# A change to a kernel

A Trainium2 kernel in Tile. Each change is traced through the code before it is run; then its result is given, and at the end why.

## The inputs

From the reference program:

~~~python
D_MODEL = 2048
BATCH = 1
SEQ = 256
DEPTH = 1
ATT_PATTERNS = ((128, 1), (512, 4), (2048, 16))
N_GROUPS_A = len(ATT_PATTERNS)
HEADS_PER_GROUP = 8
HEAD_DIM = 64
N_HEADS_A = N_GROUPS_A * HEADS_PER_GROUP
QKV_WIDTH_A = N_HEADS_A * HEAD_DIM
WIDTH_A = HEADS_PER_GROUP * HEAD_DIM
ATT_BLOCK = 128
N_REL_BUCKETS = 32
REL_MAX_DIST = 2048
NEG_INF = -1e30
CHUNK = 128
WIDTH_B = 768
N_GROUPS_B = 6
GROUP_B = WIDTH_B // N_GROUPS_B
WIDTH_C = 768
SSM_GROUP = 16
N_GROUPS_C = WIDTH_C // SSM_GROUP
SSM_STATE = 64
DT_MIN = 1e-3
DT_MAX = 1e-1
N_BRANCH = 3
D_FF = -(-8 * D_MODEL // (3 * 256)) * 256
ALPHA = (2 * DEPTH) ** 0.25
BETA = (8 * DEPTH) ** -0.25
IN_SPLIT = (QKV_WIDTH_A, QKV_WIDTH_A, QKV_WIDTH_A, 2 * WIDTH_B, WIDTH_C, N_BRANCH * D_MODEL)
IN_COLS = sum(IN_SPLIT)
kernel_name = 'hybrid_dilated_attn_gmlp_s5_deepnorm'
_first_inputs = setup_inputs
_narrow_inputs = setup_inputs
~~~

The reference program's inputs, by name, type and shape:

~~~text
x: float32 [1, 256, 2048]
w_in: float32 [1, 2048, 13056]
b_in: float32 [1, 13056]
rel_bias: float32 [32, 24]
sgu_ln_g: float32 [1, 768]
sgu_ln_b: float32 [1, 768]
w_s: float32 [1, 6, 128, 128]
b_s: float32 [1, 6, 128]
lam_re: float32 [1, 48, 64]
lam_im: float32 [1, 48, 64]
log_dt: float32 [1, 48]
b_re: float32 [1, 48, 64, 16]
b_im: float32 [1, 48, 64, 16]
c_re: float32 [1, 48, 16, 64]
c_im: float32 [1, 48, 16, 64]
d_skip: float32 [1, 768]
w_glu: float32 [1, 768, 768]
b_glu: float32 [1, 768]
w_pa: float32 [1, 512, 2048]
w_pb: float32 [1, 768, 2048]
w_pc: float32 [1, 768, 2048]
w_o: float32 [1, 2048, 2048]
ln1_g: float32 [1, 2048]
ln1_b: float32 [1, 2048]
w_ffn_in: float32 [1, 2048, 11264]
w_ffn_out: float32 [1, 5632, 2048]
ln2_g: float32 [1, 2048]
ln2_b: float32 [1, 2048]
~~~

## The kernel

This version passes the check below. Parts that the changes do not touch are left out, as marked.

~~~python
import math
from contextlib import ExitStack
import numpy as np
import concourse.bass as bass
import concourse.tile as tile
from concourse import mybir
from concourse._compat import with_exitstack
F32 = mybir.dt.float32
F32R = mybir.dt.float32r
I32 = mybir.dt.int32
AF = mybir.ActivationFunctionType
ALU = mybir.AluOpType
D = 2048
S = 256
H = 8
KD = D // 128
# ... lines 17 to 20 left out
L_TAB = 13 * 127
NJ = 24
C_UC, C_Q, C_K, C_G2, C_ZU, C_G01, C_GLU, C_DS = 0, 6, 18, 30, 46, 52, 84, 90
@with_exitstack
def hybrid_layer(ctx: ExitStack, tc: tile.TileContext, d: dict, out: bass.AP):
    nc = tc.nc
    const = ctx.enter_context(tc.tile_pool(name="const", bufs=1))
    sb = ctx.enter_context(tc.tile_pool(name="sb", bufs=1))
    psp = ctx.enter_context(tc.tile_pool(name="psp", bufs=1, space=bass.MemoryType.PSUM))
    dram = ctx.enter_context(tc.tile_pool(name="dram", bufs=1, space=bass.MemoryType.DRAM))
# ... lines 31 to 38 stand in the diff
        if n <= 256:
            t = sb.tile([128, 256], F32, tag="t1", bufs=6, name="tmp1")
        else:
            t = sb.tile([128, 512], F32, tag="t2", bufs=6, name="tmp2")
        return t[:, :n]
    def s6(shape, dt, name):
        return sb.tile(shape, dt, tag="s6", bufs=11, name=name)
    def copy_split(hi, lo, src, scale=1.0):
        A.activation(hi, src, AF.Copy, scale=scale)
        if scale == 1.0:
            V.tensor_tensor(lo, src, hi.bitcast(F32), op=ALU.subtract)
        else:
            V.scalar_tensor_tensor(lo, src, scale, hi.bitcast(F32), op0=ALU.mult, op1=ALU.subtract)
    class Unit:
        def __init__(self, src, k, n, mm, post=None, before=None, uses=1, home=None, fence=False,
                     role=None, pair=None):
            self.src, self.k, self.n = src, k, n
            self.role, self.pair = role, pair
            self.mm, self.post, self.before = mm, post, before
            self.uses, self.home, self.fence = uses, home, fence
    units = []
# ... lines 60 to 68 left out
    def wide(srcs, kk, act, post, before=None, st=None, only=None):
        st = {} if st is None else st
        total = kk * len(srcs)
        def mk(u):
            def mm(h, l):
                if u == 0:
                    st["ps"] = bank()
                wide_mm(st["ps"], h, l, act, u * kk, range(kk), total)
            return mm
        for u, src in enumerate(srcs):
            if only is None or u == only:
                last = u == len(srcs) - 1
                units.append(Unit(src, kk, 128, mk(u), (lambda: post(st["ps"])) if last else None,
                                  before if u == 0 else None))
# ... lines 83 to 93 left out
    def quad(items, act):
        sts = [{} for _ in items]
        held = []
        def mm(h, l):
            held.append((h, l))
            if len(held) == 4:
                for q in range(2):
                    for e in range(4):
                        if q == 0:
                            sts[e]["ps"] = bank()
                        wide_mm(sts[e]["ps"], *held[e], act, 0, range(4 * q, 4 * q + 4), 16)
        for i, (srcs, post) in enumerate(items):
            units.append(Unit(srcs[0], 8, 128, mm, uses=4 if i == 3 else 0, fence=True))
        for i, (srcs, post) in enumerate(items):
            wide(srcs, 8, act, post, st=sts[i], only=1)
    def quad_tiles(items, act, homes, hook):
        held = []
        def mm(h, l):
            held.append((h, l))
# ... lines 113 to 115 left out
            for t in range(2):
                for q, e in [(q, e) for q in range(2 + 2 * (1 - t)) for e in range(4)] + (
                        [(q, e) for e in range(4) for q in (2, 3)] if t else []):
                    hook(t, q, e)
                    if t == q == 0:
                        ps[e] = bank()
# ... lines 122 to 126 left out
        for half in range(2):
            for i, (srcs, post) in enumerate(items):
                units.append(Unit(srcs[half], 8, 128, mm, uses=0, home=None if half else homes[i], fence=True))
# ... lines 130 to 138 left out
    def tall(srcs, kk, n, act, post, before=None, late=None, homes=()):
        st = {}
        total = kk * len(srcs)
        first_held = len(srcs) - HL_BUFS - len(homes) if late else len(srcs)
        held = []
        def mk(u):
            def mm(h, l):
                if u == 0:
                    st["ps"] = [bank(), bank()]
                if u < first_held:
                    for t in range(2):
                        tall_mm(st["ps"][t], h, l, act, u * kk, kk, n, t, total)
                    return
                held.append((h, l))
                if u == len(srcs) - 1:
                    for t in range(2):
                        for i, (hh, ll) in enumerate(held):
                            tall_mm(st["ps"][t], hh, ll, act, (first_held + i) * kk, kk, n, t, total)
                            late(t, i)
                        post(st["ps"], t)
            return mm
        for u, src in enumerate(srcs):
            last = u == len(srcs) - 1
            units.append(Unit(src, kk, n, mk(u), (lambda: post(st["ps"])) if last and not late else None,
                              before if u == 0 else None,
# ... lines 164 to 166 left out
    def spawn(gen, rate=1, first=False):
        tasks.append((gen, rate, first))
        return gen
    def step_tasks(first):
        for it in list(tasks):
            for _ in range(it[1] if it[2] == first else 0):
                try:
                    next(it[0])
# ... lines 175 to 178 left out
    def later(fn, wait=1):
        deferred.append([fn, wait])
# ... lines 181 to 187 left out
    def finish(g):
        for it in list(tasks):
            if it[0] is g:
                for _ in g:
                    pass
                tasks.remove(it)
    with tc.manual_schedule():
        xT = sb.tile([128, KD, 512], F32R, tag="t32", bufs=1, name="xT")
        raws, hl, rest = {}, {}, {}
        def raw_tile():
            return sb.tile([128, 1024], F32, tag="raw", bufs=RAW_BUFS, name="raw")
        def load(n):
# ... lines 200 to 213 stand in the diff
            raws[n] = r
        def split_h(n):
            u = units[n]
            m = u.k * u.n
            if u.home:
                h, l = u.home()
# ... lines 220 to 252 stand in the diff
            while True:
                m = pos["h"]
                if m < pos["load"] and seq[m][1] < pos["n"] + 1 + ahead and (
                        units[seq[m][0]].home or pos["live"] < HL_BUFS):
                    split_h(seq[m][0])
                    pos["h"] += 1
                    pos["live"] += 0 if units[seq[m][0]].home else 1
                elif not top_up():
                    break
        def top_up():
# ... lines 263 to 272 stand in the diff
            return False
        def remainders(n=99):
            while pos["l"] < pos["h"] and n:
                n -= 1
                split_l(pos["seq"][pos["l"]][0])
                pos["l"] += 1
                top_up()
        s5 = {}
        bcol = const.tile([128, 96], F32, name="bcol")
        ident = const.tile([128, 128], F32, name="ident")
# ... lines 283 to 288 left out
        def add_bias(ps, col, dst, scale=1.0):
            t = tmp(256)
            A.activation(t, ps[:, 256:512], AF.Identity, bias=bcol[:, col:col + 1], scale=scale)
# ... lines 292 to 295 left out
        big = {}
        def post_uc(c):
            def post(ps):
                if c == 0:
                    big["uT"] = s6([128, 6, 256], F32, "uT")
                add_bias(ps, C_UC + c, big["uT"][:, c, :])
                if c == 5:
                    spawn(s5_block(0))
                    spawn(tables())
            return post
        def post_qk(nm, c, col, scale):
            def post(ps):
                if c % 6 == 0:
                    big[nm, c // 6] = s6([128, 6, 256], F32, f"{nm}{c // 6}")
                add_bias(ps, col + c, big[nm, c // 6][:, c % 6, :], scale)
            return post
        def load_row(nm, g, n):
            def before():
                big["row"] = tmp(n)
                nc.sync.dma_start(big["row"], d[nm][g * n:(g + 1) * n].partition_broadcast(128))
            return before
        def post_v(g):
            def post(ps):
                bv = big["row"]
                for t in range(2):
                    if g == 0:
                        big["v", t] = s6([128, 1536], F32, f"v{t}")
                    V.tensor_tensor(big["v", t][:, g * 512:(g + 1) * 512], ps[t], bv, op=ALU.add)
                if g == 2:
                    marks["att"] = spawn(attention(), first=True)
# ... lines 326 to 334 left out
        def post_zv(g):
            def post(ps):
                for t in range(2):
                    A.activation(z0v(t)[:, g * 384:(g + 1) * 384], ps[t][:, :384], AF.Copy)
                if g == 1:
                    finish(marks["att"])
                    marks["gmlp"] = spawn(gmlp())
            return post
        def s5_setup():
            P = s5["P"]
            PI = s5["i"]
            keep = const.tile([128, 3, NJ, 2], F32, name="s5keep")
            bm = s6([128, 2, NJ, 32], F32, "bm")
            bb = s6([128, 2, NJ, 32], F32, "bb")
            tmpb = s6([128, 2, NJ, 32], F32, "bbt")
# ... lines 350 to 352 left out
            lr, li, ldt = P[:, 0, :], P[:, 1, :], P[:, 2, :]
            def new():
                return P[:, free.pop(), :]
            pt = new()
            def ts(o, a, s1, s2, op0, op1=None):
                if op1 is None:
                    G.tensor_scalar(o, a, s1, None, op0=op0)
                else:
                    G.tensor_scalar(o, a, s1, s2, op0=op0, op1=op1)
            def tt(o, a, b, op):
                G.tensor_tensor(o, a, b, op=op)
            def stt(o, a, s, b, op0, op1):
                ts(pt, a, s, None, op0)
                tt(o, pt, b, op1)
            MAGIC = 12582912.0
            def exp(x):
# ... lines 369 to 371 left out
                ts(k, k, MAGIC, None, ALU.subtract)
# ... lines 373 to 375 left out
                for c in (1.0 / 120, 1.0 / 24, 1.0 / 6, 0.5, 1.0, 1.0):
                    tt(p, p, r, ALU.mult)
                    ts(p, p, c, None, ALU.add)
                ts(PI, k, 126.0, 8388608.0, ALU.add, ALU.mult)
                tt(p, p, PI.bitcast(F32), ALU.mult)
# ... lines 381 to 384 left out
            tt(th, li, dt, ALU.mult)
            ts(k, th, 1.0 / (2 * math.pi), MAGIC, ALU.mult, ALU.add)
            ts(k, k, MAGIC, None, ALU.subtract)
# ... lines 388 to 391 left out
            tt(q, r, r, ALU.mult)
            tt(x, lr, dt, ALU.mult)
            mag = exp(x)
            n2, t, cr, ci = new(), new(), new(), new()
            tt(n2, lr, lr, ALU.mult)
            tt(t, li, li, ALU.mult)
            tt(n2, n2, t, ALU.add)
            for _ in range(8):
                yield
# ... lines 401 to 408 left out
            for _ in range(4):
                yield
# ... lines 411 to 415 left out
            tt(ai, mag, sn, ALU.mult)
            ts(ai, ai, 2.0, None, ALU.mult)
            ts(m1, mag, 1.0, None, ALU.subtract)
            tt(ar1, mag, cm, ALU.mult)
            for ri in range(2):
                tt(keep[:, 0, :, ri], mag, ar1, ALU.add)
            tt(ar1, ar1, m1, ALU.add)
            ts(keep[:, 1, :, 0], ai, -1.0, None, ALU.mult)
            ts(keep[:, 1, :, 1], ai, 1.0, None, ALU.mult)
            tt(cr, ar1, lr, ALU.mult)
            tt(t, ai, li, ALU.mult)
            tt(cr, cr, t, ALU.add)
            tt(cr, cr, n2, ALU.mult)
            tt(ci, ai, lr, ALU.mult)
            tt(t, ar1, li, ALU.mult)
            tt(ci, ci, t, ALU.subtract)
            tt(ci, ci, n2, ALU.mult)
            s5["cm"] = s6([128, 2, NJ, 32], F32, "cm")
# ... lines 434 to 436 left out
            for p, m, op in ((0, 1, ALU.subtract), (1, 0, ALU.add)):
                G.tensor_tensor(bb[:, p], bm[:, p], crb, op=ALU.mult)
                G.tensor_tensor(tmpb[:, p], bm[:, m], cib, op=ALU.mult)
                G.tensor_tensor(bb[:, p], bb[:, p], tmpb[:, p], op=op)
            for _ in range(5):
                yield
            bbT = s6([128, 6, 2, 128], F32, "bbT")
            for c3 in range(3):
                ps = bank("sd")
# ... lines 446 to 450 left out
                A.activation(bbT[:, c3 * 2:c3 * 2 + 2].rearrange("p a b c -> p (a b c)"), ps, AF.Copy)
            s5["bbT"] = bbT
        def s5_block(b):
            if b == 0:
                while any(it[0] is marks["s5"] for it in tasks):
                    yield
                cm = s5["cm"]
                A.activation(cm[:, 1].rearrange("p j h -> p (j h)"), cm[:, 1].rearrange("p j h -> p (j h)"),
                             AF.Copy, scale=-1.0)
# ... lines 460 to 463 left out
            for cp in range(3):
                for j2 in range(2):
                    jjs = (2 * j2, 2 * j2 + 1)
                    pq = {jj: bank("sd") for jj in jjs}
# ... lines 468 to 476 left out
                    for jj in jjs:
                        A.activation(Xq[:, 2 * cp:2 * cp + 2, jj],
                                     pq[jj].rearrange("p (c r t) -> p c r t", c=2, r=2), AF.Copy)
                    yield
            t1 = sb.tile([128, NJ, 2], F32, tag="sc", bufs=2, name="t1")
            t2 = sb.tile([128, NJ, 2], F32, tag="sc", bufs=2, name="t2")
# ... lines 483 to 485 left out
            for t in range(128):
# ... lines 487 to 493 left out
                G.tensor_tensor(t1, keep[:, 0], prev, op=ALU.mult)
                G.tensor_tensor(t2, keep[:, 1], prev[:, :, ::-1], op=ALU.mult)
                G.tensor_tensor(cur, cur, t1, op=ALU.add)
                G.tensor_tensor(cur, cur, t2, op=ALU.add)
            if b == 0:
                G.tensor_copy(st, X[:, :, :, col(127)])
        def s5_out(b):
            uT, X, cm = big["uT"], s5["X"], s5["cm"]
            for c in range(6):
                ps = bank("sd")
# ... lines 504 to 511 left out
                yield
            if b == 0:
                spawn(s5_block(1))
            else:
                for c in range(6):
                    if c % 3 == 0:
                        big["yc", c // 3] = s6([128, 3, 512], F32R, f"yc{c // 3}")
                    y = big["yc", c // 3][:, c % 3, :]
                    if c == 0:
                        for i in range(2):
                            A.activation(uT[:, 3 * i:3 * i + 3, :], uT[:, 3 * i:3 * i + 3, :], AF.Gelu_apprx_tanh)
                        yield
                    copy_split(y[:, 0:256], y[:, 256:512], uT[:, c, :])
                    yield
# ... lines 526 to 529 left out
        def post_glu(c):
            def post(ps):
                if c % 3 == 0:
                    big["yc2", c // 3] = s6([128, 3, 512], F32R, f"yc2{c // 3}")
                if c == 0:
                    big["gs"] = s6([128, 6, 256], F32, "gs")
# ... lines 536 to 538 left out
                def rest():
                    V.scalar_tensor_tensor(s, s, 1.0, big["uT"][:, c, :], op0=ALU.add, op1=ALU.mult)
                    later(lambda: copy_split(y[:, 0:256], y[:, 256:512], s, 0.5), 0)
                def tanh():
                    A.activation(s, s, AF.Tanh, scale=0.5)
                    later(rest, 0)
                later(tanh)
            return post
        def tables():
# ... lines 548 to 550 left out
            tb = s6([8, 12, 127], F32, "tb")
            tb2 = tmp(127)[0:8]
            oh = s6([33, 1524], F32, "oh")
            nc.sync.dma_start(oh, d["oh"][:, 0:1524])
            oh2 = tmp(127)[0:33]
            nc.sync.dma_start(oh2, d["oh"][:, 1524:1651])
            for _ in range(5):
                yield
            for blk in range(4):
                ps = bank("sd")
# ... lines 561 to 576 left out
            for _ in range(4):
                yield
            for h2 in range(4):
                nc.sync.dma_start(s2[2 * h2:2 * h2 + 2].rearrange("h p l -> p h l"),
                                  s1[2 * h2:2 * h2 + 2].unsqueeze(0).to_broadcast([64, 2, L_TAB]))
                yield
            big["tab"] = s2
        def load_bias(h, t):
            bt = tmp()
# ... lines 586 to 594 left out
        def attention():
            order = [(hp, e) for hp in range(4) for e in range(2)]
            big["ya"] = [s6([128, 2, 512], F32R, f"ya{i}") for i in range(2)]
            nxt = [load_bias(0, t) for t in range(2)]
            yield
            pT = [[big["z0"][:, 12 + 2 * t:14 + 2 * t, :].rearrange("p a b -> p (a b)") for t in range(2)], None]
            def values(hp):
                ya = bank("sd")
# ... lines 603 to 612 left out
                copy_split(y[:, 0:256], y[:, 256:512], ya[:, 0:256])
            for n, (hp, e) in enumerate(order):
# ... lines 615 to 621 left out
                lg = [bank("sd"), bank("sd")]
# ... lines 623 to 632 left out
                yield
                pn = [tmp(256), tmp(256)]
                sm = [sb.tile([128, 4], F32, tag="sm", bufs=4, name="sm") for _ in range(2)]
                for t in range(2):
                    V.tensor_tensor_reduce(p[t], lg[t], p[t], -1.0, 3.0e38, ALU.add, ALU.min, sm[t][:, 0:1])
                    A.activation(p[t], p[t], AF.Exp, bias=sm[t][:, 0:1], scale=-1.0, accum_out=sm[t][:, 1:2])
# ... lines 639 to 644 left out
                yield
                pt = [bank("sd"), bank("sd")]
# ... lines 647 to 650 left out
                if e == 1:
                    pT[1] = [tmp(), tmp()]
                for t in range(2):
                    A.activation(pT[e][t], pt[t], AF.Copy)
                yield
            values(3)
        def gmlp():
            row = [tmp(384) for _ in range(2)]
            big["gm"] = s6([128, 2, 768], F32, "gm")
            mask = tmp()
# ... lines 661 to 663 left out
            for i, nm in enumerate(("sgu_g", "sgu_b")):
                nc.sync.dma_start(big["gm"][:, i, :], d[nm].partition_broadcast(128))
            nc.sync.dma_start(mask, d["mask"])
            def load_w(g):
                wms.append(tmp())
# ... lines 669 to 671 left out
            yield
            big["zu"] = s6([128, 6, 256], F32, "zu")
            zv = big["zv"] = s6([128, 2, 768], F32, "zv")
            for t in range(2):
# ... lines 676 to 678 left out
                yield
            for t in range(2):
                A.activation(zv[:, t, :], z0v(t), AF.Gelu_apprx_tanh)
# ... lines 682 to 684 left out
            for i in range(2):
                A.activation(big["zu"][:, 3 * i:3 * i + 3, :], big["z0"][:, 3 * i:3 * i + 3, :], AF.Gelu_apprx_tanh)
            yield
            for t in range(2):
# ... lines 689 to 691 left out
                yield
            rstd(mv[:, :, 1], rs, 2)
            yield
            for t in range(2):
                V.tensor_scalar(zv[:, t, :], zv[:, t, :], mv[:, t, 0:1], rs[:, t:t + 1],
                                op0=ALU.subtract, op1=ALU.mult)
                yield
            gm = big["gm"]
            for t in range(2):
                V.tensor_tensor(zv[:, t, :], zv[:, t, :], gm[:, 0, :], op=ALU.mult)
                yield
                V.tensor_tensor(zv[:, t, :], zv[:, t, :], gm[:, 1, :], op=ALU.add)
                yield
            bs = s6([128, 6, 256], F32, "bs")
# ... lines 706 to 710 left out
            for g in range(2):
                mask_w(g)
                yield
            for g in range(6):
# ... lines 715 to 717 left out
                ps = bank("sd")
# ... lines 719 to 721 left out
                yield
                if g % 3 == 0:
                    big["yb", g // 3] = s6([128, 3, 512], F32R, f"yb{g // 3}")
# ... lines 725 to 728 left out
                yield
                y = big["yb", g // 3][:, g % 3, :]
                copy_split(y[:, 0:256], y[:, 256:512], bs[:, g, :])
        eps = const.tile([128, 2], F32, name="eps")
        for i in range(2):
            G.memset(eps[:, i:i + 1], (EPS, 4 * EPS)[i])
        def rstd(var, out, n, i=0, fill=None):
            w = sb.tile([128, 4, 2], F32, tag="nw", bufs=2, name="nw")
            v, r, t, y = (w[:, i, :n] for i in range(4))
            A.activation(r, var, AF.Sqrt, bias=eps[:, i:i + 1])
# ... lines 739 to 753 left out
        def post_gate(f, b):
            def post(ps):
                if (f, b) == (0, 0):
                    big["gx"] = s6([128, 6, 256], F32, "gx")
                if b == 2 and f % 6 == 0:
                    big["g2", f // 6] = s6([128, 6, 256], F32, f"g2{f // 6}")
                s = gate(f, b)
                add_bias(ps, (C_G2 + f) if b == 2 else C_G01 + 2 * f + b, s)
                later(lambda: A.activation(s, s, AF.Tanh, scale=0.5))
# ... lines 763 to 769 left out
        def p_unit(f, b, before=None):
            k0, k1 = ((0, 4), (4, 10), (10, 16))[b]
            st = {}
            def mm(h, l):
                st["ps"] = o = bank()[:, 0:256]
# ... lines 775 to 780 left out
            def post():
                if (f, b) == (0, 0):
                    big["mab"] = sb.tile([128, 16, 256], F32, tag="t16", bufs=1, name="mab")
                if b == 2 and f % 3 == 0:
                    big["m", f // 3] = s6([128, 3, 512], F32R, f"m{f // 3}")
                g, m = gate(f, b), big["mab"][:, f, :]
                V.scalar_tensor_tensor(g if b else m, g, 1.0, st["ps"], op0=ALU.add, op1=ALU.mult)
                if b:
                    (G if b == 2 else V).tensor_tensor(m, m, g, op=ALU.add)
                if b == 2:
                    y = big["m", f // 3][:, f % 3, :]
                    later(lambda: copy_split(y[:, 0:256], y[:, 256:512], m))
            units.append(Unit(d["w_p"][f, :, k0:k1, :].rearrange("p k c -> p (k c)"), k1 - k0, 128, mm, post, before))
# ... lines 794 to 800 left out
        def load_res(g):
            def before():
# ... lines 803 to 806 left out
                big["x"] = [tmp(), tmp()]
                for t in range(2):
                    nc.sync.dma_start(big["x"][t], d["x_tok"][t * 128:(t + 1) * 128, g * 512:(g + 1) * 512])
            return before
        def post_o(g):
            def post(ps, t=None):
                for e in range(2) if t is None else [t]:
                    residual(g, ps[e], e, big["x"][e], zcols(e, g), 2 * ALPHA)
                if t is not None:
                    norm_stats(t, 1, lambda: ln1_norm(V, t, 0, 0))
                    ln1_norm(V, t, 0, 1)
                    for e, c in ((G, 1), (V, 2), (G, 3)) if t == 0 else ((G, 2),):
                        ln1_norm(e, t, c)
            return post
        def late_o(t, i):
# ... lines 822 to 825 left out
            if t and i > 2:
                split_h(pos["seq"][pos["h"]][0])
                pos["h"] += 1
                pos["live"] += 1
# ... lines 830 to 834 left out
        def norm(eng, t, z, wg, wb_, part=None):
            mv = big["mv", t]
            if eng is V:
                if part != 1:
                    big["u"] = tmp()[:, :z.shape[1]]
                    V.scalar_tensor_tensor(big["u"], z, mv[:, 0:1], wg, op0=ALU.subtract, op1=ALU.mult)
                if part != 0:
                    V.scalar_tensor_tensor(z, big["u"], mv[:, 2:3], wb_, op0=ALU.mult, op1=ALU.add)
            else:
                A.activation(z, z, AF.Identity, scale=mv[:, 2:3], bias=mv[:, 3:4])
                G.tensor_tensor(z, z, wg, op=ALU.mult)
                G.tensor_tensor(z, z, wb_, op=ALU.add)
        def ln1_load():
            big["ln1"] = [s6([128, 3, 512], F32, "ln1") for _ in range(3)]
            for i, nm in enumerate(("ln1_g", "ln1_b")):
# ... lines 850 to 856 left out
        def ln1_turn(t, c):
            ps = bank("sd")
# ... lines 859 to 861 left out
        def ln1_split(t, c):
            y = big["x1T"][:, c * 4:c * 4 + 4, :]
            copy_split(y[:, :, t * 128:(t + 1) * 128], y[:, :, 256 + t * 128:256 + (t + 1) * 128],
                       big["turn", t, c].rearrange("p (k t) -> p k t", k=4))
        def ln1_hook(t, q, e):
# ... lines 867 to 872 left out
            elif (t, q, e) == (0, 3, 0):
                turn(1, 0)
                ln1_norm(G, 1, 3)
                remainders(2)
            elif (t, q, e) == (1, 0, 2):
                turn(1, 1)
                remainders(1)
            elif (t, q, e) == (1, 1, 0):
                turn(1, 2)
                remainders()
            elif (t, q, e) == (1, 1, 3):
                turn(1, 3)
            elif (t, q) == (2, 0):
                pos["live"] -= 1
# ... lines 887 to 889 left out
        def home_x1(i):
            def home():
                if i == 0:
                    big["x1T"] = sb.tile([128, KD, 512], F32R, tag="t32", bufs=1, name="x1T")
                w = big["x1T"][:, 4 * i + 4:4 * i + 8, :].rearrange("p k t -> p (k t)")
# ... lines 895 to 908 left out
        def home_s6():
            return s6([128, 1024], F32R, "preh"), s6([128, 1024], F32R, "prel")
        def act_x1(k):
            return big["x1T"][:, k, :]
        def h_tile(f):
# ... lines 914 to 918 left out
            if ("h", i) not in big:
                big["h", i] = s6([128, 3, 512], F32R, f"h{i}")
# ... lines 921 to 923 left out
        def sum_halves(ps):
            s = tmp(256)
            A.activation(s, ps[:, 256:512], AF.Copy)
            V.tensor_tensor(s, ps[:, 0:256], s, op=ALU.add)
            return s
        def post_f1(f, up):
            def post(ps):
                s = sum_halves(ps)
                if not up:
                    w = tmp(256)
                    A.activation(w, s, AF.Tanh, scale=0.5)
                    V.scalar_tensor_tensor(w, w, 1.0, s, op0=ALU.add, op1=ALU.mult)
                    big["silu"] = w
                else:
                    w = big["silu"]
                    V.tensor_tensor(w, w, s, op=ALU.mult)
                    y = h_tile(f)
                    copy_split(y[:, 0:256], y[:, 256:512], w, 0.5)
            return post
        def first_sums():
            big["zd"] = dram.tile([128, 2, D], F32, name="zd")
            for t in range(2):
# ... lines 946 to 973 stand in the diff
        def act_s(s, i):
            a = big["S"][:, s, i, :]
            return a[:, 0:128], a[:, 128:256]
        def three(ps, a, h, l, start, stop):
            T.matmul(ps, lhsT=a[0], rhs=h, start=start, stop=False)
            T.matmul(ps, lhsT=a[1], rhs=h, start=False, stop=False)
# ... lines 980 to 1032 stand in the diff
                for n, m in ((6, 3), (5, 8)):
                    V.tensor_tensor(c[n], P[m], c[n], op=ALU.add)
                def rest(t):
# ... lines 1036 to 1067 stand in the diff
                    h_tile(f)
                    y = big["h0"][:, f:f + n] if f < 12 else big["h", (f - 12) // 3][:, f % 3:f % 3 + n]
# ... lines 1070 to 1077 stand in the diff
                    big["st"] = sb.tile([128, 2, 4, 6], F32, tag="lnst", bufs=1, name="lnst")
                for e in range(2) if t is None else [t]:
                    residual(g, ps[e], e, zcols(e, g), zcols(e, g), ALPHA)
                if t is not None:
                    norm_stats(t, 0, lambda: ln2_norm(V, t, 0, 512, 0))
                    ln2_norm(V, t, 0, 512, 1)
                    ln2_norm(V, t, 0, 512, 2)
                    if t == 0:
                        for e, c in ((G, 512), (V, 1024), (G, 1536)):
                            ln2_norm(e, t, c, 512)
                    else:
                        for c in (1536, 1792):
                            norm(G, t, big["z"][:, t, c:c + 256], *(big["ln2"][:, i, c:c + 256] for i in range(2)))
                        for e, c, n in ((V, 512, 512), (G, 1536, 256), (V, 1024, 512), (G, 1792, 256)):
                            ln2_norm(e, t, c, n, None if e is V else 2)
            return post
        def ln2_load():
            big["z"] = sb.tile([128, 2, D], F32, tag="t16", bufs=1, name="z")
# ... lines 1096 to 1101 stand in the diff
        def ln2_norm(eng, t, c, n, part=None):
            w, z = big["ln2"], big["z"][:, t, c:c + n]
            if part != 2:
                norm(eng, t, z, w[:, 0, c:c + n], w[:, 1, c:c + n], part)
            if part is None or part == 2:
                orows = out.rearrange("(i r) c -> r i c", r=4)
                for r in range(2):
                    nc.sync.dma_start(orows[2 * t + r, :, c:c + n], z[64 * r:64 * r + 64])
        quad([(wb(c), post_uc(c)) for c in range(4)], actx)
        for c in range(4, 6):
            wide(wb(c), 8, actx, post_uc(c))
        for c in range(12):
            wide(wb(6 + c), 8, actx, post_qk("q", c, C_Q, 0.125))
        for c in range(12):
            wide(wb(18 + c), 8, actx, post_qk("k", c, C_K, 1.0))
        for g in range(3):
            tall([d["w_v"][g, i].rearrange("p k c -> p (k c)") for i in range(8)], 2, 512, actx, post_v(g),
                 before=load_row("b_v", g, 512))
        for c in range(6):
            wide(wb(46 + c), 8, actx, post_zu(c), before=before_z if c == 0 else None)
        for g in range(2):
            tall([d["w_zv"][g, i].rearrange("p k c -> p (k c)") for i in range(8)], 2, 384, actx, post_zv(g))
        def gates(f, b):
            wide(wb(30 + f if b == 2 else 52 + 2 * f + b), 8, actx, post_gate(f, b))
        def glu(c):
            wide([d["w_glu"][c].rearrange("p k c -> p (k c)")], 6, act_yc, post_glu(c),
                 before=(lambda: finish(marks["y1"])) if c == 0 else None)
        marks["a"] = len(units)
# ... lines 1130 to 1139 left out
        marks["glu"] = len(units)
# ... lines 1141 to 1146 left out
        for g in range(4):
            if g == 0:
                marks["o"] = len(units)
            tall([d["w_o"][g, i].rearrange("p k c -> p (k c)") for i in range(8)], 2, 512, act_m, post_o(g),
                 before=load_res(g), late=late_o if g == 3 else None,
                 homes=[home_x1(i) for i in range(3)] if g == 3 else ())
        f1 = []
        marks["f1"] = len(units)
        for f in range(NF):
            for up in range(2):
                f1.append(([d["w_f1"][2 * f + up, :, u * 8:(u + 1) * 8, :].rearrange("p k c -> p (k c)")
                            for u in range(2)], post_f1(f, up)))
        quad_tiles(f1[:4], act_x1, [home_x24(i) for i in range(3)] + [home_s6], ln1_hook)
        for i, (srcs, post) in enumerate(f1):
            if 4 <= i < 8 * FIRST:
                wide(srcs, 8, act_x1, post, before=first_sums if i == 4 else None)
        for g in range(FIRST, LAST + 1):
# ... lines 1164 to 1170 stand in the diff
                 homes=[home_h(i) for i in range(3)] if g == 3 else ())
        Y0, Y1 = marks["a"] - 4, marks["glu"] - 7
        x_raw = sb.tile([128, KD, 256], F32, tag="t16", bufs=1, name="x_raw")
        def load_x(k0, k1):
            nc.sync.dma_start(x_raw[:, k0:k1, :], d["xT"][:, k0:k1, :])
        def split_x(k0, k1):
            y = xT[:, k0:k1, :]
            copy_split(y[:, :, 0:256], y[:, :, 256:512], x_raw[:, k0:k1, :])
        first_w = [[raw_tile()] + [sb.tile([128, 1024], F32R, tag=nm, bufs=HL_BUFS, name=nm) for nm in ("wh", "wl")]
                   for _ in range(4)]
        def load_w4(e, q):
            cs = slice(512 * q, 512 * q + 512)
            nc.sync.dma_start(first_w[e][0][:, cs], units[e].src[:, cs])
        def split_w4(e, q):
            r, h, l = (a[:, 512 * q:512 * q + 512] for a in first_w[e])
            copy_split(h, l, r)
            hl[e] = first_w[e][1:]
        s5["P"] = sb.tile([128, 40, NJ], F32, tag="x24", bufs=1, name="s5p")
        nc.gpsimd.dma_start(s5["P"][:, 0:3, :], d["s5p"])
# ... lines 1190 to 1201 left out
        G.tensor_scalar(bcol[:, C_Q:C_Q + 12], bcol[:, C_Q:C_Q + 12], 0.125, None, op0=ALU.mult)
# ... lines 1203 to 1205 left out
        for e in range(1, 4):
            split_w4(e, 0)
        split_x(4, 8)
        for e in range(4):
            split_w4(e, 1)
        split_x(8, 12)
        split_x(12, 16)
        seq = [(m, m) for m in range(len(units))]
        first = marks["f1"]
        seq = seq[:first] + seq[first + 4:]
# ... lines 1216 to 1222 stand in the diff
        for n, u in enumerate(units):
            pos["n"] = n
            if not u.fence:
                advance(AHEAD)
            if not u.fence and (n not in hl or n in raws or u.uses != 1):
                remainders()
            if u.before:
                u.before()
            u.mm(*hl.pop(n))
            pos["live"] -= u.uses
            if n == Y0:
                spawn(s5_out(0), 3)
            if n == Y1:
                marks["y1"] = spawn(s5_out(1), 2)
# ... lines 1237 to 1241 left out
            if not u.fence and not (n + 1 < len(units) and units[n + 1].fence):
                remainders()
_OUT = (S, D)
# ... lines 1245 to 1267 left out
def _lay_out(inp):
# ... lines 1269 to 1272 left out
    o["xT"] = x.T.reshape(KD, 128, S).transpose(1, 0, 2)
# ... lines 1274 to 1327 left out
def kernel(**inputs):
# ... lines 1329 to 1339 left out
    return r.results[0]["out_0_dram"].reshape(1, S, D)
~~~

## The check

Each version is built for the chip and then run in the instruction-level simulator with its race detector on. The run must end, and the outputs must be finite and agree with the reference within bounds. A version can fail by a data race, a semaphore race, a deadlock, NaN or inf, wrong values, a read of memory that it has not written, or a refusal by the build. The simulator fills memory that was never written with NaN and refuses most reads of bytes that still belong to an earlier tile. Tile gives a tile its slot at its first write; tiles of one tag take their slots in the order in which the code first writes them, while other ready work may be reordered; a deadlock over slots is found when the kernel is built.

## Change 1, to the kernel above

~~~diff
--- before.py
+++ after.py
@@ -31,8 +31,9 @@
     V, A, G, T = nc.vector, nc.scalar, nc.gpsimd, nc.tensor
     RAW_BUFS, HL_BUFS, AHEAD = 4, 4, 4
     PAD = 80
-    SP = 4
-    FIRST, LAST = 1, 9
+    PAIRS = (3, 4)
+    SP = len(PAIRS)
+    FIRST, LAST = 1, 10
     def bank(tag="mm"):
         return psp.tile([128, 512], F32, tag=tag, bufs=4, name=f"ps_{tag}")
     def tmp(n=512):
@@ -200,14 +201,9 @@
             u = units[n]
             if u.role in ("t1", "tt"):
                 return
-            if u.role == "g":
-                r = u.pair["g"] = s6([128, 1536], F32, "gt")
-                pos["g"] += 1
-            else:
-                r = raw_tile()
-                pos["raw"] += 1
-            if u.role == "u":
-                u.pair["u"] = r
+            r = raw_tile()
+            if u.role:
+                u.pair[u.role] = r
             dst = r[:, :u.k * u.n]
             nc.sync.dma_start(dst if len(u.src.shape) == 2 else dst.rearrange("p (f c) -> p f c", f=u.src.shape[1]),
                               u.src)
@@ -220,33 +216,32 @@
             else:
                 h = sb.tile([128, 1024], F32R, tag="wh", bufs=HL_BUFS, name="wh")
                 l = sb.tile([128, 1024], F32R, tag="wl", bufs=HL_BUFS, name="wl")
-            if u.role == "g":
+            if u.role == "g" and "t" not in u.pair:
                 combine(u.pair)
             elif u.role == "t1":
-                raws[n] = u.pair["g"][:, 1024:1536]
+                raws[n] = u.pair["t"][:, 0:512]
             elif u.role == "tt":
-                raws[n] = u.pair["t"]
+                raws[n] = u.pair["t"][:, 512:1536]
+                if u.pair["next"]:
+                    combine(u.pair["next"])
             A.activation(h[:, :m], raws[n][:, :m], AF.Copy)
             hl[n] = rest[n] = (h, l)
         def combine(p):
-            p["t"] = s6([128, 1024], F32, "tt")
+            p["t"] = s6([128, 1536], F32, "tt")
             b = [p[e][:, 0:1024].rearrange("p (f k c) -> p k f c", f=4, k=2) for e in "gu"]
             b11, b21, b12, b22 = b[0][:, 0], b[0][:, 1], b[1][:, 0], b[1][:, 1]
-            t1, t2, t4 = (a.rearrange("p (f c) -> p f c", f=4)
-                          for a in (p["g"][:, 1024:1536], p["t"][:, 0:512], p["t"][:, 512:1024]))
-            G.tensor_tensor(t1, b12, b11, op=ALU.subtract)
-            G.tensor_tensor(b12, b22, b12, op=ALU.subtract)
-            G.tensor_tensor(t2, b12, b11, op=ALU.add)
-            G.tensor_tensor(t4, b21, t2, op=ALU.subtract)
+            t1, t2, t4 = (p["t"][:, 512 * i:512 * i + 512].rearrange("p (f c) -> p f c", f=4) for i in range(3))
+            V.tensor_tensor(t1, b12, b11, op=ALU.subtract)
+            V.tensor_tensor(b12, b22, b12, op=ALU.subtract)
+            V.tensor_tensor(t2, b12, b11, op=ALU.add)
+            V.tensor_tensor(t4, b21, t2, op=ALU.subtract)
         def split_l(n):
             u = units[n]
             m = u.k * u.n
             h, l = rest.pop(n)
             V.tensor_tensor(l[:, :m], raws.pop(n)[:, :m], h[:, :m].bitcast(F32), op=ALU.subtract)
-            if u.role in (None, "u"):
+            if u.role not in ("t1", "tt"):
                 pos["raw"] -= 1
-            elif u.role == "tt":
-                pos["g"] -= 1
         pos = {}
         def advance(ahead):
             seq = pos["seq"]
@@ -263,10 +258,10 @@
             seq = pos["seq"]
             if pos["load"] < len(seq):
                 u = units[seq[pos["load"]][0]]
-                if u.role == "g" and pos["g"] >= u.pair["ahead"] or u.role in (None, "u") and pos["raw"] >= RAW_BUFS:
-                    return False
-                if u.role in ("t1", "tt") and pos["load"] - pos["l"] > 16:
-                    return False
+                if u.role not in ("t1", "tt"):
+                    if pos["raw"] >= RAW_BUFS:
+                        return False
+                    pos["raw"] += 1
                 load(seq[pos["load"]][0])
                 pos["load"] += 1
                 return True
@@ -946,28 +941,24 @@
                 nc.sync.dma_start(big["zd"][:, t, :], big["z"][:, t, :])
             spawn(sums())
         def sums():
-            srs = []
-            for j in range(SP // 2):
-                xr = s6([128, 4, 256], F32, "xr")
-                x = big["x1T"][:, 4 * j:4 * j + 4, :].bitcast(F32)
-                G.tensor_tensor(xr, x[:, :, 0:256], x[:, :, 256:512], op=ALU.add)
-                sr = s6([128, 4, 2, 128], F32, "sr")
-                a = xr.rearrange("p (i k) (t c) -> p k t i c", k=2, t=2)
-                a11, a21, a12, a22 = a[:, 0, 0], a[:, 0, 1], a[:, 1, 0], a[:, 1, 1]
-                G.tensor_tensor(sr[:, 0], a21, a22, op=ALU.add)
-                G.tensor_tensor(sr[:, 1], sr[:, 0], a11, op=ALU.subtract)
-                G.tensor_tensor(sr[:, 2], a11, a21, op=ALU.subtract)
-                G.tensor_tensor(sr[:, 3], a12, sr[:, 1], op=ALU.subtract)
-                srs.append(sr)
-            for _ in range(3):
-                yield
+            xr = s6([128, 4, 256], F32, "xr")
+            x = big["x1T"][:, 2 * PAIRS[0]:2 * PAIRS[0] + 4, :].bitcast(F32)
+            V.tensor_tensor(xr, x[:, :, 0:256], x[:, :, 256:512], op=ALU.add)
+            yield
+            sr = s6([128, 4, 2, 128], F32, "sr")
+            a = xr.rearrange("p (i k) (t c) -> p k t i c", k=2, t=2)
+            a11, a21, a12, a22 = a[:, 0, 0], a[:, 0, 1], a[:, 1, 0], a[:, 1, 1]
+            V.tensor_tensor(sr[:, 0], a21, a22, op=ALU.add)
+            V.tensor_tensor(sr[:, 1], sr[:, 0], a11, op=ALU.subtract)
+            V.tensor_tensor(sr[:, 2], a11, a21, op=ALU.subtract)
+            V.tensor_tensor(sr[:, 3], a12, sr[:, 1], op=ALU.subtract)
+            yield
             big["S"] = sb.tile([128, 4, SP, 256], F32R, tag="t16", bufs=1, name="S")
-            for j in range(SP // 2):
-                o = big["S"][:, :, 2 * j:2 * j + 2, :]
-                for s in range(4):
-                    copy_split(o[:, s, :, 0:128], o[:, s, :, 128:256], srs[j][:, s])
-                    if s % 2:
-                        yield
+            for s in range(4):
+                o = big["S"][:, s]
+                copy_split(o[:, :, 0:128], o[:, :, 128:256], sr[:, s])
+                if s % 2:
+                    yield
         def act2(t, k):
             a = big["x1T"][:, k, :]
             return a[:, t * 128:(t + 1) * 128], a[:, 256 + t * 128:256 + (t + 1) * 128]
@@ -980,53 +971,51 @@
             T.matmul(ps, lhsT=a[0], rhs=l, start=False, stop=stop)
         def seven(g):
             P = {}
+            tags = ("mm", "sd") if g % 2 == 0 else ("sd", "mm")
             def cols(w, j):
                 return w.rearrange("p (f k c) -> p k f c", f=4, k=2)[:, j]
-            def prod(n, a, h, l, i):
-                if i == 0 and n not in P:
-                    P[n] = bank("sd" if n in (1, 5, 6, 7) else "mm")
-                three(P[n], a, h, l, i == 0, n in (1, 5, 6, 7) and i == SP - 1)
+            def prod(n, a, h, l, start, stop):
+                if n not in P:
+                    P[n] = bank(tags[n in (1, 5, 6, 7)])
+                three(P[n], a, h, l, start, stop)
             def mk(role, i):
                 def mm(h, l):
+                    z = 2 * PAIRS[i]
+                    ends = i == 0, i == SP - 1
                     if role == "g":
-                        prod(1, act2(0, 2 * i), cols(h, 0), cols(l, 0), i)
-                        prod(2, act2(0, 2 * i + 1), cols(h, 1), cols(l, 1), i)
+                        prod(1, act2(0, z), cols(h, 0), cols(l, 0), *ends)
+                        prod(2, act2(0, z + 1), cols(h, 1), cols(l, 1), False, False)
                     elif role == "u":
-                        prod(7, act_s(2, i), cols(h, 0), cols(l, 0), i)
-                        prod(3, act_s(3, i), cols(h, 1), cols(l, 1), i)
+                        prod(7, act_s(2, i), cols(h, 0), cols(l, 0), *ends)
+                        prod(3, act_s(3, i), cols(h, 1), cols(l, 1), False, False)
                     elif role == "t1":
-                        prod(5, act_s(0, i), h[:, 0:512], l[:, 0:512], i)
+                        prod(5, act_s(0, i), h[:, 0:512], l[:, 0:512], *ends)
                     else:
-                        prod(6, act_s(1, i), h[:, 0:512], l[:, 0:512], i)
-                        prod(4, act2(1, 2 * i + 1), h[:, 512:1024], l[:, 512:1024], i)
+                        prod(6, act_s(1, i), h[:, 0:512], l[:, 0:512], *ends)
+                        prod(4, act2(1, z + 1), h[:, 512:1024], l[:, 512:1024], False, False)
                 return mm
             def mk8(up, i):
                 def mm(h, l):
                     for t in range(2):
-                        n = ((2, 4), (3, 8))[up][t]
-                        if n == 8 and i == SP:
-                            P[8] = bank("mm")
                         for j in range(2):
-                            three(P[n], act2(t, 2 * i + j), cols(h, j), cols(l, j),
-                                  n == 8 and (i, j) == (SP, 0), (i, j) == (7, 1))
+                            prod(((2, 4), (3, 8))[up][t], act2(t, 2 * i + j), cols(h, j), cols(l, j),
+                                 (i, j) == (0, 0), (i, j) == (7, 1))
                 return mm
             def begin():
                 if g > FIRST:
                     spawn(turns(g - 1))
             def evict():
-                c = P["c"] = {n: tmp() for n in (1, 7, 5, 6)}
-                for n in (1, 7, 5, 6):
-                    A.activation(c[n], P[n], AF.Copy)
-                G.tensor_tensor(c[6], c[1], c[6], op=ALU.add)
-                G.tensor_tensor(c[7], c[6], c[7], op=ALU.add)
-                G.tensor_tensor(c[6], c[6], c[5], op=ALU.add)
-                G.tensor_tensor(c[5], c[7], c[5], op=ALU.add)
+                c = P["c"] = {n: tmp() for n in (1, 7, 6, 5)}
+                A.activation(c[1], P[1], AF.Copy)
+                V.tensor_tensor(c[6], P[6], c[1], op=ALU.add)
+                V.tensor_tensor(c[7], P[7], c[6], op=ALU.add)
+                V.tensor_tensor(c[6], P[5], c[6], op=ALU.add)
+                V.tensor_tensor(c[5], P[5], c[7], op=ALU.add)
             def gates_():
                 c = P["c"]
-                for n, m in ((1, 2), (7, 4)):
+                P["w"] = [tmp(), tmp()]
+                for t, (n, m) in enumerate(((1, 2), (7, 4))):
                     V.tensor_tensor(c[n], P[m], c[n], op=ALU.add)
-                P["w"] = [tmp(), tmp()]
-                for t, n in enumerate((1, 7)):
                     A.activation(P["w"][t], c[n], AF.Tanh, scale=0.5)
             def ups():
                 c = P["c"]
@@ -1036,32 +1025,36 @@
                     w, a, b = P["w"][t], c[(1, 7)[t]], c[(6, 5)[t]]
                     V.scalar_tensor_tensor(w, w, 1.0, a, op0=ALU.add, op1=ALU.mult)
                     V.tensor_tensor(w, w, b, op=ALU.mult)
-                rest(0)
-                later(lambda: rest(1), 0)
+                    if t == 0:
+                        later(lambda: rest(1), 0)
+                later(lambda: rest(0), 0)
                 big["w", g] = P["w"]
             src = [d["w_f1"][8 * g + up:8 * g + 8:2].rearrange("f p k c -> p f k c") for up in range(2)]
+            pairs = [{} for _ in PAIRS]
+            for i, p in enumerate(pairs):
+                p["next"] = pairs[i + 1] if i + 1 < SP else None
             for i in range(8):
                 s = [a[:, :, 2 * i:2 * i + 2, :].rearrange("p f k c -> p f (k c)") for a in src]
-                if i < SP:
-                    pair = {"ahead": 3 if g < 9 else 2}
-                    units.append(Unit(s[0], 8, 128, mk("g", i), role="g", pair=pair,
+                if i in PAIRS:
+                    e = PAIRS.index(i)
+                    pair = pairs[e]
+                    units.append(Unit(s[0], 8, 128, mk("g", e), role="g", pair=pair))
+                    units.append(Unit(s[1], 8, 128, mk("u", e), role="u", pair=pair))
+                    units.append(Unit(None, 4, 128, mk("t1", e), role="t1", pair=pair))
+                    units.append(Unit(None, 8, 128, mk("tt", e), role="tt", pair=pair,
+                                      post=evict if e == SP - 1 else None))
+                else:
+                    units.append(Unit(s[0], 8, 128, mk8(0, i), post=gates_ if i == 7 else None,
                                       before=begin if i == 0 else None))
-                    units.append(Unit(s[1], 8, 128, mk("u", i), role="u", pair=pair))
-                    units.append(Unit(None, 4, 128, mk("t1", i), role="t1", pair=pair))
-                    units.append(Unit(None, 8, 128, mk("tt", i), role="tt", pair=pair,
-                                      post=evict if i == SP - 1 else None))
-                else:
-                    units.append(Unit(s[0], 8, 128, mk8(0, i), post=gates_ if i == 7 else None))
                     units.append(Unit(s[1], 8, 128, mk8(1, i), post=ups if i == 7 else None))
         def turns(g):
-            tag = "mm" if g < LAST else "sd"
-            for _ in range(6 if g < LAST else 2):
+            tag = "mm" if g % 2 == 0 and g < LAST else "sd"
+            for _ in range(3):
                 yield
             for t in range(2):
                 ps = bank(tag)
                 for f in range(4):
                     T.transpose(ps[:, f * 128:(f + 1) * 128], big["w", g][t][:, f * 128:(f + 1) * 128], ident)
-                yield
                 f = 4 * g
                 while f < 4 * g + 4:
                     n = min(4 * g + 4, 12 if f < 12 else f + 3 - f % 3) - f
@@ -1070,8 +1063,7 @@
                     copy_split(y[:, :, t * 128:(t + 1) * 128], y[:, :, 256 + t * 128:256 + (t + 1) * 128],
                                ps.rearrange("p (f c) -> p f c", f=4)[:, f - 4 * g:f - 4 * g + n], 0.5)
                     f += n
-                for _ in range(3 if g < LAST else 1):
-                    yield
+                yield
         def post_f2(g):
             def post(ps, t=None):
                 if (g, t) == (0, None):
@@ -1096,6 +1088,7 @@
             for t in range(2):
                 nc.sync.dma_start(big["z"][:, t, :], big["zd"][:, t, :])
             w = sb.tile([128, 2, D], F32, tag="t32", bufs=1, name="ln2w")
+            spawn(turns(LAST))
             for i, nm in enumerate(("ln2_g", "ln2_b")):
                 nc.sync.dma_start(w[:, i, :], d[nm].partition_broadcast(128))
             big["ln2"] = w
@@ -1164,7 +1157,7 @@
             seven(g)
         for i, (srcs, post) in enumerate(f1):
             if i >= 8 * LAST + 8:
-                wide(srcs, 8, act_x1, post, before=(lambda: spawn(turns(LAST))) if i == 8 * LAST + 8 else None)
+                wide(srcs, 8, act_x1, post)
         for g in range(4):
             tall([d["w_f2"][g, i].rearrange("p k c -> p (k c)") for i in range(22)], 2, 512, act_h, post_f2(g),
                  before=ln2_load if g == 0 else None, late=(lambda t, i: None) if g == 3 else None,
@@ -1216,7 +1209,7 @@
         for i in range(4):
             at = marks["o"] + 10 + 4 * i
             seq.insert(at + i, (first + i, at))
-        pos.update(load=4, h=4, l=4, live=4, raw=0, g=0, seq=seq)
+        pos.update(load=4, h=4, l=4, live=4, raw=0, seq=seq)
         while top_up():
             pass
         marks["s5"] = spawn(s5_setup())
~~~

### Trace

1. The hunks, in order.
- Constants: `PAIRS = (3, 4)`, `SP` 4 to 2, `LAST` 9 to 10.
- `load`: role "g" moves from an `s6` tile to `raw_tile()`.
- `split_h`, `combine`: `p["t"]` becomes `s6([128, 1536])` holding t1, t2, t4; ops move from G to V; the next pair is combined early at "tt".
- `split_l`, `top_up`: `pos["g"]` goes, and `pos["raw"]` is counted in `top_up`.
- `sums`: one `xr`, one `sr`, x1T slices 6:10, `S` of `[128, 4, 2, 256]` on tag "t16".
- `seven`: PSUM tags "mm" and "sd" alternate with g; start/stop flags are rearranged.
- `evict`, `gates_`, `ups`: V reads PSUM directly; `rest(0)` is deferred.
- Unit list: pairs at i = 3, 4, `begin` on the `mk8(0, 0)` unit.
- `turns`: tag by parity, 3 yields first, fewer yields later.
- `ln2_load` spawns `turns(LAST)`; the old spawn goes; `g=0` leaves `pos`.

2. Does any f1 item remain after `seven(10)`? `D_FF` = ceil(16384/768)·256 = 22·256 = 5632 = 44·128, which agrees with 22 w_f2 units of k = 2. So `f1` has 88 items, and `i >= 8 * LAST + 8` = 88 selects none. `src` for g = 10 slices `80+up:88:2`, four entries, in bounds. The w_f2 `tall` follows `seven(10)` directly.

3. Raw slots. "g" and "u" units now take `raw_tile()`, 1024 columns, and `u.k * u.n` = 8·128 = 1024 fits. `top_up` adds 1 for every role except t1/tt, and `split_l` takes 1 off for the same roles, so at most 4 are live. `combine` needs g and u loaded. Does `split_h` of "g0" find `p["u"]`? `advance` calls `split_h` only when `pos["h"] < pos["load"]`; earlier raws are freed by `split_l`, each followed by `top_up()`, and the window holds four raws, so u0 is loaded by then on a steady run. Lines 1237 to 1241 are left out.

4. Early combine: `if u.pair["next"]: combine(u.pair["next"])` at "tt0". Order is g0, u0, t1_0, tt0, g1, u1. t1 and tt loads take no raw slot, and `load` returns at once for them. With `HL_BUFS` = 4, splitting tt0 needs the units before g0 consumed, so the live raws are at most g0, u0, g1, u1: four. Both g1 and u1 exist. At `split_h` of g1, `"t" not in u.pair` is false, so no second combine runs. The in-place `b12 = b22 - b12` precedes the split of u1, as "u" needs.

5. Slices of `p["t"]`: t1 is columns 0:512, read by "t1" with m = 4·128 = 512; "tt" reads 512:1536, so h[:, 0:512] is t2 and h[:, 512:1024] is t4, matching `prod(6, ...)` and `prod(4, ...)`. 1536·4 = 6 KiB equals the existing `s6` size (`v{t}`).

6. `sums`: `x1T[:, 6:10]` rearranged `(i k)` gives i = 0 to chunks 6, 7 and i = 1 to 8, 9; `mk` uses `z = 2 * PAIRS[i]` = 6, 8. `o[:, :, 0:128]` is `[128, 2, 128]`, as is `sr[:, s]`. `big["S"]` is set after two yields and filled after four steps; spawned at f1 item 4, it has several `wide` units plus six `mk8` units before `act_s` is first read.

7. Accumulation flags. P2, P4 start at `mk8(0, 0)`, j = 0, and P3, P8 at `mk8(1, 0)`; all stop at (7, 1). Inside the pairs P2, P3, P4 get `False, False`, a middle of an open group. P1, P7, P5, P6 start at e = 0, stop at e = 1. P8 gets only non-pair chunks; C22 for the pair chunks comes from `c[5]`. Every bank holds one group, so the warning in the Trainium skill's "PSUM — Partial Sum Buffer" about a second `first_mm` clearing a bank does not apply here.

8. `evict` algebra: c6 = P6 + P1; c7 = P7 + c6; c6 = P5 + c6; c5 = P5 + c7. These equal the old values. Each op has one PSUM input, the limit that the same page gives for VectorE. First writes go c1, c6, c7, c5 on tag "t2".

9. PSUM slots, 4 per tag. `tags[False]` holds P2, P4, P3, P8; `tags[True]` holds P1, P7, P5, P6.
- g = 1: main on "sd", products on "mm". No `turns`.
- g = 2: main on "mm", free since `evict` of g = 1. `turns(1)` uses "sd", freed by `gates_` and `ups` of g = 1; it runs on steps 4 and 5, before unit 7 opens P1, and each bank is released by its `copy_split`.
- g = 3: main on "sd"; `turns(2)` and the products on "mm", freed by `ups` of g = 2.
- g = 10: main "mm", `turns(9)` "sd". Then `turns(10)` takes "sd" since `g < LAST` fails, while `tall` takes two "mm" banks freed by `gates_`.
No tag holds more than four banks with a reader still to come.

10. "t2" slots, 6: four `c` plus two `P["w"]`. `c` of group g is freed at `rest`; `w` lives until `turns(g)`, which runs before `evict` of g+1 asks for four. `rest(0)` is deferred with wait 0 and `turns` waits three steps, so `w` is final before the transpose. How `deferred` drains is left out.

11. `turns(10)` against w_f2. It is spawned in `before` of w_f2 unit 0 and finishes by step 5. It writes h chunks 40 to 43, read by units 20 and 21. For g = 10: f = 40 gives n = min(44, 42) − 40 = 2, slice `f % 3` = 1:3 of h9; f = 42 gives n = 2, slice 0:2 of h10. Both fit three rows. The body of `h_tile` is partly left out.

12. "t16" and "t32": `z` in `ln2_load` waits for the last reader of `S`, at e = 1 of g = 10, and `ln2w` for x1T, last read at `mk8(1, 7)`. Both readers are traced earlier. `turns` reads neither tile.

13. `s6` pressure. Before: up to three `gt`, a `tt`, two `xr` and two `sr`. Now two `tt` at once. During g = 10 the live h tiles are h0 to h9 at most, and `turns(9)` (chunks 36 to 39, h8 and h9) runs before the pairs' matmuls, though `combine` is traced ahead. Ten plus two would be 12 against 11, but `h_tile` lines 914 to 923 are left out and may place some tiles elsewhere; also tt0's slot is released by the split ops of t1_0 and tt0, while `combine(next)` is traced on V before `split_l` of tt0. That would block only if all ten h tiles sat in `s6`. The total cannot be formed from the printed lines.

14. Weighing. Flags, algebra, indices and bank alternation close on printed lines. The open item is step 13, a possible slot deadlock resting on hidden lines. The riskiest new access is `combine(u.pair["next"])` writing a second `tt`; the raw side is closed by `pos["raw"] >= RAW_BUFS` with four slots. The forecast is a pass, with a build deadlock as the main alternative.

Verdict before the run: it passes the check (chance of passing: 66 in 100).

### Result

The version deadlocked.

~~~text
DeadlockException: Deadlock detected!
Tile tt_12898 (needed by I-12899, InstTensorTensor from kernel.py::234) is waiting for a slot of tag 's6' of pool 'sb' (bufs=11); all of that tag's slots are held by h0_10706, h1_10709, h2_11065, h3_11421, h4_11775, h5_11778, h6_12134, h7_12490, h8_12844, h9_12847, tt_12821.
Tile raw_12923 (needed by I-12924, InstDMACopy from kernel.py::208) is waiting for a slot of tag 'raw' (without tag= or offset=, a tile's tag is its name) of pool 'sb' (bufs=4); all of that tag's slots are held by raw_12799, raw_12817, raw_12851, raw_12878.
If the tiles on a line above must be live at the same time, raise bufs= for their tag or give some of them another tag.
  line 1330, in kernel: with tile.TileContext(nc) as tc:
~~~

## Trying a fix

Step 13 found it: at g = 10, h0 to h9 and tt_12821 fill the 11 `s6` slots. I-12899 on V needs tt_12898, while V's `split_l` read releasing tt_12821 comes later. raw_12923 likely waits behind V. The last group must combine its second pair after that read.

~~~diff
--- before.py
+++ after.py
@@ -1033,5 +1033,5 @@
             pairs = [{} for _ in PAIRS]
             for i, p in enumerate(pairs):
-                p["next"] = pairs[i + 1] if i + 1 < SP else None
+                p["next"] = pairs[i + 1] if i + 1 < SP and g < LAST else None
             for i in range(8):
                 s = [a[:, :, 2 * i:2 * i + 2, :].rearrange("p f k c -> p f (k c)") for a in src]
~~~

At g = 10 the second `combine` now comes at `split_h` of the second "g" unit, one unit after "tt", normally after `remainders` has traced the releasing read. Ten h tiles plus one tt make 11, and h10 can later take the same slot. Group 9 needs eight plus two. Two splits in one `advance` could still precede the read, and the w_f2 tail may hide another fault, but a pass is likely. Chance of passing: 84 in 100.

The patched version passed the check.

The pass confirms that keeping only one `tt` live at g = 10 closes the deadlock, and it shows no second fault in the w_f2 tail; the patched version was not run on a chip. The patch cures the fault. It gives up the early `combine` of the second pair in the last group only.

## Why change 1 failed

The rule: tiles of one tag that must be live together may not outnumber its `bufs`, and a request for a slot cannot be served by a read that itself waits behind that request.

Before the change the cap `pos["g"] >= u.pair["ahead"]`, with `3 if g < 9 else 2`, kept the count: seven h tiles, three `gt` and one `tt` at g = 8, then eight, two and one at g = 9, eleven each time. The change took the "g" tiles off `s6` together with their cap, but it let `combine(u.pair["next"])` ask for a second `tt` ahead of the read that frees the first, and it added a group with ten h tiles: twelve tiles against eleven slots.

On a chip. The build stops while the instructions are being ordered, so no program exists and nothing reaches a chip.

The trace in hindsight. Step 13 reached the fault and let it go: "Ten plus two would be 12 against 11, but `h_tile` lines 914 to 923 are left out and may place some tiles elsewhere". It overstated the gap: only lines 914 to 918 and 921 to 923 are left out, while the two lines that allocate the tile are printed. They settle it: `big["h", i] = s6([128, 3, 512], F32R, f"h{i}")`, and `turns` sends only f < 12 to `big["h0"]`, the rest to `big["h", (f - 12) // 3]`. Chunks 12 to 39 give indices 0 to 9, ten `s6` tiles, unread until w_f2. The removed `3 if g < 9 else 2` already hinted at late-group pressure, and `LAST` rose to 10.

So "The total cannot be formed from the printed lines" is false, and step 14 ranked a near-certain deadlock as an alternative while closing only the raw side. Step 4 lists g0, u0, g1, u1 as the live raws, but the `remainders()` call that closes each unit has normally traced `split_l` of g0 and u0 before tt0 is split, so later raws take their places; its conclusion that g1 and u1 are loaded holds. Steps 7, 8 and 9, on flags, algebra and banks, hold.

To carry over. When a change allocates a tile early on a shared tag, or extends a loop by one group, count that tag's live tiles where most are live, here the last group, including long-lived ones, against `bufs`. If the count exceeds `bufs` and every read that could free a slot waits behind the request, on the same engine as here or through another, forecast a deadlock.
